# A change to a kernel

A Trainium2 kernel in raw Bass. Each change is traced through the code before it is run; then its result is given, and at the end why.

## The inputs

From the reference program:

~~~python
D_MODEL = 2048
BATCH = 1
SEQ = 256
DEPTH = 2
SB_HEADS = 8
SB_HEAD_DIM = 128
SB_WIDTH = SB_HEADS * SB_HEAD_DIM
GLA_HEADS = 4
GLA_KEY_DIM = 128
GLA_VAL_DIM = 256
GLA_KEY_WIDTH = GLA_HEADS * GLA_KEY_DIM
GLA_VAL_WIDTH = GLA_HEADS * GLA_VAL_DIM
GLA_GATE_RANK = 16
GLA_GATE_NORM = 16.0
GLA_CHUNK = 64
MLA_HEADS = 16
MLA_Q_RANK = 512
MLA_KV_RANK = 512
MLA_NOPE_DIM = 128
MLA_ROPE_DIM = 64
MLA_V_DIM = 128
MLA_WIDTH = MLA_HEADS * MLA_V_DIM
ROPE_THETA = 10000.0
Q_BLOCK = 128
NORM_EPS = 1e-6
EVEN_SIZES = (SB_WIDTH, SB_WIDTH, SB_WIDTH, SB_WIDTH,
              GLA_KEY_WIDTH, GLA_KEY_WIDTH, GLA_VAL_WIDTH, GLA_VAL_WIDTH, GLA_GATE_RANK)
EVEN_IN = sum(EVEN_SIZES)
EVEN_MIX = SB_WIDTH + GLA_VAL_WIDTH
ODD_SIZES = (MLA_Q_RANK, MLA_KV_RANK, MLA_ROPE_DIM, MLA_WIDTH)
ODD_IN = sum(ODD_SIZES)
N_EVEN = (DEPTH + 1) // 2
N_ODD = DEPTH // 2
kernel_name = 'hybrid_stickbreak_gla_mla_trunk'
_drawn_inputs = setup_inputs
def setup_inputs(seed: int = 0) -> dict:
    key = jax.random.key(seed)
    ks = jax.random.split(key, 20)
    f32 = jnp.float32
    def dense(k, shape, fan_in):
        return jax.random.normal(k, shape, f32) * (fan_in ** -0.5)
    def gain(k, shape):
        return 1.0 + 0.02 * jax.random.normal(k, shape, f32)
    x = jax.random.normal(ks[0], (BATCH, SEQ, D_MODEL), f32)
    offset = jax.random.randint(ks[1], (BATCH, 1), 0, 1024, dtype=jnp.int32)
    positions = jnp.arange(SEQ, dtype=jnp.int32)[None, :] + offset
    return {
        'x': x,
        'positions': positions,
        'ln_even': gain(ks[2], (N_EVEN, D_MODEL)),
        'w_in_even': dense(ks[3], (N_EVEN, D_MODEL, EVEN_IN), D_MODEL),
        'gla_alpha_up': dense(ks[4], (N_EVEN, GLA_GATE_RANK, GLA_KEY_WIDTH), GLA_GATE_RANK),
        'gla_alpha_bias': 0.1 * jax.random.normal(ks[5], (N_EVEN, GLA_KEY_WIDTH), f32),
        'gla_norm': gain(ks[6], (N_EVEN, GLA_VAL_DIM)),
        'w_out_even': dense(ks[7], (N_EVEN, EVEN_MIX, D_MODEL), EVEN_MIX),
        'ln_odd': gain(ks[8], (N_ODD, D_MODEL)),
        'w_in_odd': dense(ks[9], (N_ODD, D_MODEL, ODD_IN), D_MODEL),
        'q_norm': gain(ks[10], (N_ODD, MLA_Q_RANK)),
        'w_q_up': dense(ks[11], (N_ODD, MLA_Q_RANK, MLA_HEADS * (MLA_NOPE_DIM + MLA_ROPE_DIM)), MLA_Q_RANK),
        'kv_norm': gain(ks[12], (N_ODD, MLA_KV_RANK)),
        'w_kv_up': dense(ks[13], (N_ODD, MLA_KV_RANK, MLA_HEADS * (MLA_NOPE_DIM + MLA_V_DIM)), MLA_KV_RANK),
        'w_out_odd': dense(ks[14], (N_ODD, MLA_WIDTH, D_MODEL), MLA_WIDTH),
        'final_norm': gain(ks[15], (D_MODEL,)),
    }
def setup_inputs(seed=0):
    import zlib
    import numpy as np
    out = dict(_drawn_inputs(seed))
    spreads = {}
    factors = {'ln_even': 3.121,
     'gla_alpha_bias': 3.44,
     'gla_norm': 7.119,
     'ln_odd': 8.0,
     'q_norm': 8.0,
     'kv_norm': 8.0,
     'final_norm': 2.743}
    for name, (base, spread) in spreads.items():
        noise = np.random.default_rng([zlib.crc32(name.encode()), seed]).standard_normal(out[name].shape)
        drawn = base * np.exp(spread * noise) if base else spread * noise
        out[name] = jnp.asarray(drawn.astype(out[name].dtype))
    for name, factor in factors.items():
        out[name] = (out[name] * factor).astype(out[name].dtype)
    return out
~~~

## The kernel

This version passes the check below. Parts that the changes do not touch are left out, as marked.

~~~python
from contextlib import ExitStack
import numpy as np
import concourse.bass as bass
from concourse import mybir
from concourse.alu_op_type import AluOpType as ALU
ACT = mybir.ActivationFunctionType
F32 = mybir.dt.float32
F32R = mybir.dt.float32r
I32 = mybir.dt.int32
P = 128
D = 2048
T = 2
KT = D // P
# ... lines 14 to 21 left out
GR = 16
ROPE = 64
QH = DH + ROPE
LAT = 512
# ... lines 26 to 39 left out
O_KR, O_GATE = 2 * LAT, 2 * LAT + ROPE
B_GQK, B_SBQK, B_MIX, B_OUT0, B_LAT, B_GATE, B_MLA, B_OUT1 = 0, 2, 6, 14, 18, 20, 24, 28
C_GQK, C_SBQK, C_MIX, C_OUT0, C_LAT, C_GATE, C_MLA = 0, 2, 6, 14, 18, 20, 24
C_OUT1 = C_MLA + 2 * PAIRS
# ... lines 44 to 55 left out
def pieces_through(c, part="even"):
    if part == "up":
        return c * 2 + (NP * B_MLA - 2 * C_MLA + 2)
    b0 = {"even": B_GQK - C_GQK, "gate": B_GATE - C_GATE, "out": B_OUT1 - C_OUT1}[part]
    return c * NP + (NP * b0 + NP)
# ... lines 61 to 68 left out
def build(nc, x, positions, ln_even, w_in_even, gla_alpha_up, gla_alpha_bias, gla_norm, w_out_even,
# ... lines 70 to 76 left out
    with ExitStack() as ctx:
        def sb(name, shape, dt=F32):
            return ctx.enter_context(nc.sbuf_tensor(name, shape, dt))
        def sem(name):
            return ctx.enter_context(nc.semaphore(name))
        ps = ctx.enter_context(nc.psum_tensor("ps", [P, 8, CW], F32))
# ... lines 83 to 86 left out
        narrow_hi, narrow_lo = narrow[:, 0:KT * ROPE], narrow[:, KT * ROPE:]
        a_hi = sb("a_hi", [P, KT, T * P], F32R)
        a_lo = sb("a_lo", [P, KT, T * P], F32R)
        xs = sb("xs", [P, T, D])
        ys = sb("ys", [P, T, D])
        even = sb("even", [P, 10240])
        work = sb("work", [P, 2048 + 3584])
        qk_t = even[:, 0:4096].rearrange("p (h q) -> p h q", h=2 * SBH)
        gqk_t = even[:, 4096:6144].rearrange("p (e t n) -> p e t n", e=2, t=T)
        g_q, g_k = even[:, 4096:5120], even[:, 5120:6144]
        k_both = even[:, 9728:10240]
        vals = even[:, 6144:10240].rearrange("p (t n) -> p t n", t=T)
        kr_raw = even[:, 5120:6144]
        kr_two_parts = narrow[:, :].rearrange("p (k a n) -> p k a n", k=KT, a=2)
# ... lines 101 to 117 stand in the diff
        sq_junk = work[:, 4096:4608]
        ga_raw = work[:, 3072:3072 + KT * GR]
        ga_two_parts = narrow[:, 0:KT * 2 * GR].rearrange("p (k a n) -> p k a n", k=KT, a=2)
        ga_hi, ga_lo = ga_two_parts[:, :, 0, :], ga_two_parts[:, :, 1, :]
        g_b = work[:, 2048:3072]
        g_u = work[:, 3072:4096]
        att = work[:, 4096:5120]
        att_x = work[:, 5120:5632]
        g_bias = work[:, 4096:4608]
        alpha_raw = work[0:6 * GR, 4608:5120]
        alpha_parts = narrow[0:6 * GR, 1024:1536]
# ... lines 129 to 131 left out
        tri_r, one_r = narrow_hi[:, 768:896], narrow_hi[:, 896:1024]
        s_hi, s_lo = ([w[:, 0:512], w[:, 512:768]] for w in (narrow_hi, narrow_lo))
# ... lines 134 to 168 left out
        x_landed = [sem(f"x_landed{n}") for n in range(4 * T)]
        gains_landed, bias_landed, alpha_landed, gla_g_landed = (sem(n) for n in ("gains_landed", "bias_landed", "alpha_landed", "gla_g_landed"))
        first_gains_landed, zeros_ready = sem("first_gains_landed"), sem("zeros_ready")
        x_half_landed = [sem(f"x_half_landed{t}") for t in range(T)]
        half_landed, half_hi, half_lo, first_hi = sem("half_landed"), sem("half_hi"), sem("half_lo"), sem("first_hi")
        pos_landed, fin_landed = sem("pos_landed"), sem("fin_landed")
        raw_landed = [sem(f"raw_landed{s}") for s in range(RAW)]
        hi_ready, lo_ready, piece_used = sem("hi_ready"), sem("lo_ready"), sem("piece_used")
        evac_a, evac_d = sem("evac_a"), sem("evac_d")
        t_done, t_free_a, t_free_d = sem("t_done"), sem("t_free_a"), sem("t_free_d")
        consts, pool_seq = sem("consts"), sem("pool_seq")
        gain_done, gain_ready = sem("gain_done"), sem("gain_ready")
        sq_ready, ms_ready, rstd_ready = sem("sq_ready"), sem("ms_ready"), sem("rstd_ready")
        silu_ready = sem("silu_ready")
        res_added = sem("res_added")
        ga_landed, ga_ready, gat_done, gat_ready, u_done, u_ready = (sem(n) for n in ("ga_landed", "ga_ready", "gat_done", "gat_ready", "u_done", "u_ready"))
        alpha_hi_ready, alpha_ready = sem("alpha_hi_ready"), sem("alpha_ready")
        ua_ready, ue_ready, g_ready, b_done, b_ready = (sem(n) for n in ("ua_ready", "ue_ready", "g_ready", "b_done", "b_ready"))
        gd_ready, ge_ready, gq_ready, lev_done, lev_copied = (sem(n) for n in ("gd_ready", "ge_ready", "gq_ready", "lev_done", "lev_copied"))
        att_ready, go_done, gy_ready, gg_ready = (sem(n) for n in ("att_ready", "go_done", "gy_ready", "gg_ready"))
        k_turned, v_written, v_turned = sem("k_turned"), sem("v_written"), sem("v_turned")
        sk_ready, sz_done, sabs_ready, sexp_ready, slog_ready, ssp_ready, ssel_ready = (sem(n) for n in ("sk_ready", "sz_done", "sabs_ready", "sexp_ready", "slog_ready", "ssp_ready", "ssel_ready"))
        sarg_done, sw_ready, swm_ready, sy_done, sy_ready = (sem(n) for n in ("sarg_done", "sw_ready", "swm_ready", "sy_done", "sy_ready"))
        ones_ready, shi_ready, slo_ready = sem("ones_ready"), sem("shi_ready"), sem("slo_ready")
        ang_ready, trig_ready = sem("ang_ready"), sem("trig_ready")
# ... lines 194 to 199 stand in the diff
            sem(n) for n in ("sc_done", "sc_max", "nmx_ready", "p_ready", "rinv_ready", "my_done", "my_ready"))
        res_gained, fin_a, fin_d, out_written = (sem(n) for n in ("res_gained", "fin_a", "fin_d", "out_written"))
        HW = CW // 2
        TAIL = 3 * CW
        def tail_half(i):
            return slice(TAIL + HW * i, TAIL + HW * i + HW)
        def halves(v, L):
            w = v.rearrange("p (m a l) -> p m a l", a=2, l=L)
            return w[:, :, 0, :], w[:, :, 1, :]
        def query_raw(s):
            heads = raw[:, s, 0:PK * 2 * QH].rearrange("p (g n) -> p g n", n=QH)
# ... lines 211 to 217 left out
        def _(sp):
# ... lines 219 to 225 left out
            def x_quarter(s):
                cols = slice(CW * s, CW * s + CW)
# ... lines 228 to 248 left out
            sp.dma_start(g_bias, gla_alpha_bias.to_broadcast([P, GH * DH])).then_inc(bias_landed, 16)
            for r in range(6):
                sp.dma_start(alpha_raw[GR * r:GR * r + GR, :], gla_alpha_up[0]).then_inc(alpha_landed, 16)
            sp.dma_start(gla_g[:, :], gla_norm.to_broadcast([P, GV])).then_inc(gla_g_landed, 16)
# ... lines 253 to 278 left out
            sp.dma_start(fin_g, final_norm.rearrange("(a d) -> a d", a=1).to_broadcast([P, D])).then_inc(fin_landed, 16)
# ... lines 280 to 290 left out
        def _(pool):
# ... lines 292 to 348 left out
            for c in (C1, C2, C3):
                step(g.tensor_scalar(turn, red[:, :, :, :], c, None, ALU.mult))
                step(g.tensor_tensor(ang[:, :, :, :], ang[:, :, :, :], turn, ALU.subtract))
# ... lines 352 to 360 left out
            for lev in range(8):
                L = P >> lev
# ... lines 363 to 368 left out
                ref = b0[:, :, L - 1:L].to_broadcast([P, GH * T * P // (2 * L), L])
                g.tensor_tensor(e0, ref, b0, ALU.subtract).then_inc(gd_ready, 1)
# ... lines 371 to 375 left out
                else:
                    g.tensor_tensor(e1, b1, ref, ALU.subtract).then_inc(gd_ready, 1)
# ... lines 378 to 388 left out
            def two_heads(i, turned=False):
                for par in range(2):
                    g.tensor_copy(k_head[par], even[:, bass.ds(i * 512 + (2048 + 256 * par), 256)]).then_inc(sk_ready, 1)
# ... lines 392 to 409 left out
            for n in range(2):
                pool.wait_ge(silu_ready, 4 + n)
                pool.wait_ge(evac_a, C_MIX + 6 + 2 * n)
                for t in range(T):
                    v = ys[:, t, SBH * DH + CW * n:SBH * DH + CW * n + CW].rearrange("p (h e) -> p h e", h=2)
                    g.tensor_tensor(v, v, gla_g[:, :].unsqueeze(1).to_broadcast([P, 2, GV]), ALU.mult).then_inc(gg_ready, 1)
            inverse_root(16, 24, GV, 2 + 8)
            def add_residual(c0, n):
                pool.wait_ge(evac_a, c0 + n + 1)
# ... lines 419 to 424 left out
                step(g.tensor_tensor(ssum[:, dst:dst + 2], v[:, :, 0], v[:, :, 1], ALU.add))
            g.tensor_tensor(ident_two[:, :], ident[:, 0:ROPE], ident[:, ROPE:P], ALU.add).then_inc(consts, 1)
            pool.sem_inc(res_added, 2)
            for n in range(4):
                add_residual(C_OUT0, n)
            stream_sums(24, 2)
            inverse_root(2, 4, D, None)
            for t in range(T):
                g.tensor_copy(cos4[:, t, :, :], cos_[:, t, 0, :].unsqueeze(1).to_broadcast([P, 4, ROPE // 2]))
                g.tensor_copy(sin4[:, t, 0:2, :], sin_[:, t, 1, :].unsqueeze(1).to_broadcast([P, 2, ROPE // 2]))
                g.tensor_copy(sin4[:, t, 2:4, :], sin_[:, t, 0, :].unsqueeze(1).to_broadcast([P, 2, ROPE // 2])).then_inc(table_ready, 1)
# ... lines 436 to 442 stand in the diff
            g.tensor_tensor(m2[:, :, 0:h2], kr_tok[:, :, h2:], sin_[:, :, 0, :], ALU.mult)
            g.tensor_tensor(m2[:, :, h2:], kr_tok[:, :, 0:h2], sin_[:, :, 1, :], ALU.mult).then_inc(rope_seq, 1)
            pool.wait_ge(rope_seq, 1)
            for h in range(2):
                g.tensor_tensor(kr_two[:, :, :, h, :], m1.rearrange("p t (a c) -> p t a c", a=2), m2.rearrange("p t (a c) -> p t a c", a=2),
                                ALU.add).then_inc(kr_roped, 1)
            inverse_root(4, 8, LAT, 22)
            pool.wait_ge(rstd_ready, 4)
            for n in range(4):
                kind, t = divmod(n, T)
                part = lat[:, t, LAT * kind:LAT * kind + LAT]
                g.tensor_scalar(part, part, rstd[:, 4 + n:5 + n], None, ALU.mult).then_inc(lat_ready, 1)
            with pool.Fori(0, PAIRS) as p:
                pool.wait_ge(evac_d, p * 2 + (C_MLA + 1))
                g.tensor_tensor(q_rot, q_cos, q_sin, ALU.add).then_inc(rope_seq, 1)
# ... lines 458 to 473 left out
        def _(act):
            a = nc.scalar
            def high_part(ring, s, w):
                if w != PK * 2 * QH:
                    return a.activation(w_hi[:, ring, 0:w], raw[:, s, 0:w], ACT.Copy)
                nope, rope = query_raw(s)
                a.activation(query_nope(w_hi, ring), nope, ACT.Copy)
                a.activation(query_rope(w_hi, ring)[:, 0, :, :, :], rope[:, 0, :, :, :], ACT.Copy)
                return a.activation(query_rope(w_hi, ring)[:, 1, :, :, :], rope[:, 1, :, :, :], ACT.Copy)
            def piece(b, s, w=FULL):
                act.wait_ge(piece_used, b * NP + (s - RING + 1))
# ... lines 485 to 492 left out
            def evac(par, c, dst, scale=1.0, func=ACT.Copy, part="even"):
                act.wait_ge(piece_used, pieces_through(c, part))
                a.activation(dst, ps[:, 2 * par, :][:, 0:dst.shape[-1]], func, scale=scale).then_inc(evac_a, 1)
            def prep(us, gain=None):
                def step(s, banks=(0, 1)):
                    for bank in banks:
                        act.wait_ge(t_done, 2 * us[s] + bank + 1)
                        k = 4 * s + 2 * bank
                        if gain is None:
                            ins = a.activation(a_hi[:, k:k + 2, :], ps[:, 4 + bank, :].rearrange("p (k n) -> p k n", k=2), ACT.Copy)
                        else:
                            for kk in range(2):
                                ins = a.activation(a_hi[:, k + kk, :], ps[:, 4 + bank, 256 * kk:256 * kk + 256], ACT.Copy,
# ... lines 506 to 514 left out
            for half in range(2):
                for t in range(T):
                    cols = slice(HW * half, HW * half + HW)
# ... lines 518 to 521 left out
            a.activation(w_hi[:, 0, 0:CW], raw[:, 0, 0:CW], ACT.Copy).then_inc(half_hi, 1)
            act.wait_ge(gain_ready, 1)
            act.wait_ge(t_done, 1)
            for kk in range(2):
                a.activation(a_hi[:, kk, :], ps[:, 4, 256 * kk:256 * kk + 256], ACT.Copy,
                             scale=gain_t[:, kk:kk + 1]).then_inc(t_free_a if kk else first_hi, 1)
            act.wait_ge(raw_landed[0], 16)
            a.activation(w_hi[:, 0, CW:], raw[:, 0, CW:], ACT.Copy).then_inc(hi_ready, 1)
            x_prep(0, (1,))
            for s in range(1, RING):
# ... lines 532 to 534 left out
                a.activation(w_hi[:, s, :], raw[:, s, :], ACT.Copy).then_inc(hi_ready, 1)
            def gates_split():
                act.wait_ge(ga_landed, 16)
                a.activation(ga_hi, ga_raw.rearrange("p (k n) -> p k n", k=KT), ACT.Copy).then_inc(ga_ready, 1)
# ... lines 539 to 542 left out
            def heads_out(c):
# ... lines 544 to 546 left out
                a.activation(dst, ps[:, 4, :].rearrange("p (h q) -> p h q", h=2), ACT.Copy, scale=scale).then_inc(t_free_a, 1)
# ... lines 548 to 552 left out
            def alpha_high():
                act.wait_ge(alpha_landed, 16 * 6)
                a.activation(alpha_parts, alpha_raw, ACT.Copy).then_inc(alpha_hi_ready, 1)
# ... lines 556 to 560 left out
            for c in range(C_MIX):
# ... lines 562 to 570 left out
                evac(par, c, stg[par][:, 0, :], r0)
# ... lines 572 to 578 left out
            def two_heads(i, between=None, turned=False):
                ahead(i * 2 + B_MIX, between=between)
                evac(0, i * 2 + C_MIX, vals[:, 0, bass.ds(i * CW, CW)], r0)
                a.preload_act_table_set("natural_log_exp_and_others")
                if turned:
                    act.wait_ge(evac_d, i * 2 + (C_MIX + 1))
# ... lines 585 to 594 left out
                for par in range(2):
                    act.wait_ge(ssel_ready, i * 2 + (par + 1))
                    a.activation(s_hi[par], sp_[par], ACT.Copy).then_inc(shi_ready, 1)
# ... lines 598 to 603 left out
                evac(1, i * 2 + (C_MIX + 1), ys[:, 0, bass.ds(i * CW, CW)], r0, ACT.Silu)
                act.wait_ge(evac_d, i * 2 + (C_MIX + 2))
# ... lines 606 to 609 left out
            a.activation(tri_r, neg_tri[:, :], ACT.Copy).then_inc(ones_ready, 1)
            a.activation(one_r, neg_one[:, :], ACT.Copy).then_inc(ones_ready, 1)
# ... lines 612 to 621 left out
            def outputs(b, c, added, plans, part="even", end=False):
                for n, plan in enumerate(plans):
# ... lines 624 to 628 left out
                    evac(n % 2, c + n, stg[n % 2][:, 0, :], part=part)
            def stream_squares(n, c, added, a0):
                def fn():
                    act.wait_ge(res_added, n + 3 + added)
                    act.wait_ge(evac_d, c + n + 1)
# ... lines 634 to 647 left out
            evac(0, C_LAT, lat[:, 0, 0:CW], r1)
            def kr_weights():
                act.wait_ge(kr_landed, 16)
                a.activation(kr_hi, kr_raw.rearrange("p (k n) -> p k n", k=KT), ACT.Copy).then_inc(krw_ready, 1)
            ahead(B_LAT + 1, between={4: [kr_weights]})
            evac(1, C_LAT + 1, lat[:, 0, CW:2 * CW], r1)
            def latent_squares():
                act.wait_ge(evac_a, C_GATE)
                act.wait_ge(evac_d, C_GATE)
                for n in range(4):
                    kind, t = divmod(n, T)
                    squares(lat[:, t, CW * kind:CW * kind + CW], ssum[:, 4 + n:5 + n], sq_junk)
            def kr_taken():
                act.wait_ge(kr_done, 1)
# ... lines 662 to 673 stand in the diff
                ahead(B_GATE + n, following=UP if n == 3 else FULL, between=between)
                cols = slice(CW * n, CW * n + CW)
                evac(n % 2, C_GATE + n, ys[:, 0, cols], r1, ACT.Silu, part="gate")
                act.wait_ge(evac_d, C_GATE + n + 1)
                a.activation(ys[:, 1, cols], ys[:, 1, cols], ACT.Silu).then_inc(silu_ready, 1)
            act.wait_ge(rstd_ready, 4)
            z_prep = prep(STEPS_Z)
            def softmax(p):
                act.wait_ge(nmx_ready, p + 1)
                for t in (1, 0):
                    for h in range(2):
                        cols = (slice(0, P), slice(P, 384))[t]
# ... lines 686 to 688 left out
            def weights_out(p):
                act.wait_ge(t_done, 2 * U_LAST + 1 if p is None else p * 2 + (2 * (U_MLA - 1) + 1))
                a.activation(p_t[:, 0, :], ps[:, 4, 0:384], ACT.Copy).then_inc(t_free_a, 1)
            def turn_of(i, par, first=False, last=False):
                p = i * 2 + par
                nxt = (FULL,) * 4 if last else UP
                def up_piece(k):
                    act.wait_ge(piece_used, p * 4 + (NP * B_MLA + 4 + k - (RING - 1)))
                    s = 4 * (1 - par) + k
                    act.wait_ge(raw_landed[s], i * 16 + (16 * (B_MLA + 1) + (16 if par else 0)))
                    high_part(k, s, nxt[k]).then_inc(hi_ready, 1)
# ... lines 700 to 709 stand in the diff
                if not first:
                    weights_out(p)
                up_piece(3)
            turn_of(0, 0, first=True)
            turn_of(0, 1)
            with act.Fori(1, PAIRS // 2 - 1) as i:
                turn_of(i, 0)
                turn_of(i, 1)
            turn_of(PAIRS // 2 - 1, 0)
            turn_of(PAIRS // 2 - 1, 1, last=True)
            z_prep(0)
            softmax(PAIRS - 1)
            outputs(B_OUT1, C_OUT1, 4, (
# ... lines 723 to 725 left out
                {3: [stream_squares(2, C_OUT1, 4, 32)]}), part="out", end=True)
            for t in range(T):
# ... lines 728 to 732 left out
                for n, part in enumerate((xs[:, t, 2 * CW:3 * CW], xs[:, t, CW + HW:2 * CW])):
                    a.activation(part, part, ACT.Copy, scale=rstd[:, 8 + t:9 + t]).then_inc(fin_a, 1)
                    act.wait_ge(fin_a, 2 * t + n + 1)
                    act.dma_start(out_d[t][:, 2 * CW:3 * CW] if n == 0 else out_d[t][:, CW + HW:2 * CW], part).then_inc(out_written, 16)
        @block.vector
        def _(dve):
            v = nc.vector
            def low_part(ring, s, w):
                if w != PK * 2 * QH:
                    return v.tensor_tensor(w_lo[:, ring, 0:w], raw[:, s, 0:w], w_hi[:, ring, 0:w].bitcast(F32), ALU.subtract)
                nope, rope = query_raw(s)
                v.tensor_tensor(query_nope(w_lo, ring), nope, query_nope(w_hi, ring).bitcast(F32), ALU.subtract)
                for kk in range(PK):
                    ins = v.tensor_tensor(query_rope(w_lo, ring)[:, kk, :, :, :], rope[:, kk, :, :, :],
                                          query_rope(w_hi, ring)[:, kk, :, :, :].bitcast(F32), ALU.subtract)
# ... lines 748 to 757 left out
            def evac(par, c, dst, scale, part="even"):
                dve.wait_ge(piece_used, pieces_through(c, part))
                v.tensor_scalar(dst, ps[:, 2 * par + 1, :][:, 0:dst.shape[-1]], scale, None, ALU.mult).then_inc(evac_d, 1)
            def prep(us, gain=None):
                def step(s, banks=(0, 1)):
                    for bank in banks:
                        k = 4 * s + 2 * bank
                        dve.wait_ge(t_free_a, freed(us[s]) + bank + 1)
                        if gain is None:
                            ins = v.tensor_tensor(a_lo[:, k:k + 2, :], ps[:, 4 + bank, :].rearrange("p (k n) -> p k n", k=2),
                                                  a_hi[:, k:k + 2, :].bitcast(F32), ALU.subtract)
                        else:
                            for kk in range(2):
                                ins = v.scalar_tensor_tensor(
                                    out=a_lo[:, k + kk, :], in0=ps[:, 4 + bank, 256 * kk:256 * kk + 256],
                                    scalar=gain_t[:, gain + k + kk:gain + k + kk + 1],
                                    in1=a_hi[:, k + kk, :].bitcast(F32), op0=ALU.mult, op1=ALU.subtract)
# ... lines 775 to 781 left out
            v.tensor_tensor(w_lo[:, 0, 0:CW], raw[:, 0, 0:CW], w_hi[:, 0, 0:CW].bitcast(F32), ALU.subtract).then_inc(half_lo, 1)
# ... lines 783 to 785 left out
            v.tensor_tensor(w_lo[:, 0, CW:], raw[:, 0, CW:], w_hi[:, 0, CW:].bitcast(F32), ALU.subtract).then_inc(lo_ready, 1)
# ... lines 787 to 791 left out
            def gates_split():
# ... lines 793 to 795 left out
                v.tensor_tensor(ga_lo, ga_raw.rearrange("p (k n) -> p k n", k=KT), ga_hi.bitcast(F32), ALU.subtract).then_inc(ga_ready, 1)
            r0, r1 = rstd[:, 0:1], rstd[:, 1:2]
            def decayed(lev):
                L = P >> lev
# ... lines 800 to 815 left out
            def copied(lev):
# ... lines 817 to 821 left out
                L = P >> lev
                dve.wait_ge(consts, 9)
                dve.wait_ge(lev_done, levels_done(lev + 1))
                for t in range(T):
                    dve.wait_ge(lev_copied, levels_copied(lev) + t)
                    v.copy_predicated(att[:, 512 * t:512 * t + 512].rearrange("p (h b a l) -> p h b a l", h=GH, a=2, l=L)[:, :, :, 1, :],
                                      masks[:, lev - 1, t, :].bitcast(I32).rearrange("p (b l) -> p b l", l=L).unsqueeze(1).to_broadcast([P, GH, P // (2 * L), L]),
# ... lines 829 to 834 left out
            def alpha_low():
                rows = slice(4 * GR, 6 * GR)
                dve.wait_ge(alpha_hi_ready, 1)
                v.tensor_tensor(alpha_parts[rows, :], alpha_raw[rows, :], alpha_parts[rows, :].bitcast(F32), ALU.subtract).then_inc(alpha_ready, 1)
            def gates_taken():
# ... lines 840 to 844 left out
                v.tensor_tensor(ga_parts[2 * GR:4 * GR, :], down, ga_parts[0:2 * GR, :].bitcast(F32), ALU.subtract).then_inc(gat_ready, 1)
# ... lines 846 to 853 left out
            def log_gates():
                dve.wait_ge(ue_ready, 2)
                v.scalar_tensor_tensor(out=g_u, in0=g_u, scalar=0.0, in1=g_e2, op0=ALU.min, op1=ALU.subtract).then_inc(g_ready, 1)
# ... lines 857 to 860 left out
            for c in range(C_MIX):
# ... lines 862 to 870 left out
                evac(par, c, stg[par][:, 1, :], r1)
# ... lines 872 to 877 left out
            def two_heads(i, between=None):
                ahead(i * 2 + B_MIX, between=between)
                evac(0, i * 2 + C_MIX, vals[:, 1, bass.ds(i * CW, CW)], r1)
# ... lines 881 to 888 left out
                def keys_rest():
                    for par in range(2):
                        dve.wait_ge(shi_ready, i * 2 + (par + 1))
                        v.tensor_tensor(s_lo[par], sp_[par], s_hi[par].bitcast(F32), ALU.subtract).then_inc(slo_ready, 1)
                ahead(i * 2 + (B_MIX + 1), between={2: [keys_rest]})
                evac(1, i * 2 + (C_MIX + 1), ys[:, 1, bass.ds(i * CW, CW)], r1)
                dve.wait_ge(silu_ready, 2)
                dve.wait_ge(evac_a, C_MIX + 2)
                dve.wait_ge(silu_ready, i + 1)
                dve.wait_ge(evac_a, i * 2 + C_MIX)
# ... lines 899 to 914 left out
            def outputs(b, c, plans, part="even", end=False):
                for n, plan in enumerate(plans):
# ... lines 917 to 920 left out
                    dve.wait_ge(piece_used, pieces_through(c + n, part))
                    dst = xs[:, 1, CW * n:CW * n + CW]
                    v.tensor_tensor(dst, dst, ps[:, 2 * (n % 2) + 1, :], ALU.add).then_inc(evac_d, 1)
# ... lines 924 to 931 left out
            evac(0, C_LAT, lat[:, 1, 0:CW], r1)
            def kr_weights():
                dve.wait_ge(krw_ready, 1)
                v.tensor_tensor(kr_lo, kr_raw.rearrange("p (k n) -> p k n", k=KT), kr_hi.bitcast(F32), ALU.subtract).then_inc(krw_ready, 1)
            ahead(B_LAT + 1, between={5: [kr_weights]})
            evac(1, C_LAT + 1, lat[:, 1, CW:2 * CW], r1)
            def kr_scaled():
                dve.wait_ge(kr_back, 1)
                for t in range(T):
                    v.tensor_scalar(kr_tok[:, t, :], ps[:, 7, 256 + ROPE * t:256 + ROPE * t + ROPE], rstd[:, 2 + t:3 + t],
                                    None, ALU.mult).then_inc(kr_evac, 1)
# ... lines 943 to 950 stand in the diff
                ahead(B_GATE + n, following=UP if n == 3 else FULL, between=between)
                evac(n % 2, C_GATE + n, ys[:, 1, CW * n:CW * n + CW], r1, part="gate")
            dve.wait_ge(rstd_ready, 4)
            def weighted(i, par):
                dve.wait_ge(my_done, i * 4 + (2 * par + 2))
                for h in range(2):
                    for t in range(T):
                        y = ys[:, t, bass.ds(i * (4 * DH) + (2 * par + h) * DH, DH)]
                        v.scalar_tensor_tensor(out=y, in0=ps[:, 3, (2 * h + t) * DH:(2 * h + t + 1) * DH],
                                               scalar=rinv[:, 2 * h + t:2 * h + t + 1], in1=y,
                                               op0=ALU.mult, op1=ALU.mult).then_inc(my_ready, 1)
# ... lines 962 to 969 left out
            def masked(p):
                for t in (1, 0):
                    dve.wait_ge(sc_done, p * 2 + (2 - t))
                    v.memset(idle[:, t:t + 1], 0.0)
                    for h in range(2):
                        cols = (slice(0, P), slice(P, 384))[t]
# ... lines 976 to 978 left out
                dve.wait_ge(sc_max, p * 4 + 4)
                v.tensor_scalar(nmx[:, :], mx[:, :], -MLA_SCALE, None, ALU.mult).then_inc(nmx_ready, 1)
            def turn_of(i, par, before=None, older=None, last=False):
                p = i * 2 + par
                nxt = (FULL,) * 4 if last else UP
                def up_piece(k):
                    dve.wait_ge(hi_ready, p * 4 + (NP * B_MLA + 5 + k))
                    low_part(k, 4 * (1 - par) + k, nxt[k]).then_inc(lo_ready, 1)
                if before is not None:
                    masked(p - 1)
                if older is not None:
# ... lines 990 to 1004 stand in the diff
                up_piece(3)
            dve.wait_ge(consts, 11)
            dve.wait_ge(table_out, 2)
            turn_of(0, 0)
            turn_of(0, 1, before=(0, 0))
            with dve.Fori(1, PAIRS // 2 - 1) as i:
                turn_of(i, 0, before=(i - 1, 1), older=(i - 1, 0))
                turn_of(i, 1, before=(i, 0), older=(i - 1, 1))
            i = PAIRS // 2 - 1
            turn_of(i, 0, before=(i - 1, 1), older=(i - 1, 0))
            turn_of(i, 1, before=(i, 0), older=(i - 1, 1), last=True)
# ... lines 1016 to 1022 left out
            outputs(B_OUT1, C_OUT1, (
                {1: [lambda: z_prep(1)], 2: [lambda: weights_out(PAIRS, last=True)], 3: [lambda: z_prep(2)], 4: [last_weighted], 5: [lambda: z_prep(3)]},
                {}, {}, {}), part="out", end=True)
# ... lines 1026 to 1052 left out
        def _(pe):
            m = nc.tensor
            def project(n0, c, par, wait=True, tiles=NP, k0=0, s0=0, n=CW, before=None, close=True, opened=False):
                if wait:
                    pe.wait_ge(evac_a, c - 1)
                    pe.wait_ge(evac_d, c - 1)
                for j in range(tiles):
# ... lines 1060 to 1063 left out
                    for kk in range(PK):
# ... lines 1065 to 1067 left out
                        for t in range(T):
                            acc = ps[:, 2 * par + t, 0:n]
                            tok = slice(t * P, t * P + P)
                            m.matmul(acc, a_hi[:, k, tok], hi, start=first, stop=False)
                            m.matmul(acc, a_hi[:, k, tok], lo, start=False, stop=False)
                            ins = m.matmul(acc, a_lo[:, k, tok], hi, start=False, stop=last)
                    ins.then_inc(piece_used, 1)
# ... lines 1075 to 1103 left out
            def both_parts(out_, n, ks):
                for k in ks:
                    w = narrow[:, 2 * n * k:2 * n * k + 2 * n]
                    m.matmul(out_, w, a_hi[:, k, :], start=k == 0, stop=False)
                    ins = m.matmul(out_, w, a_lo[:, k, :], start=False, stop=k == KT - 1)
# ... lines 1109 to 1136 left out
            def opening_first():
                def products(a, w, kk):
                    for t in range(T):
                        ins = m.matmul(ps[:, t, :], a[:, kk, t * P:t * P + P], w[:, 0, kk * CW:kk * CW + CW],
                                       start=kk == 0 and a is a_hi and w is w_hi, stop=False)
# ... lines 1142 to 1144 left out
                products(a_hi, w_hi, 0)
                pe.wait_ge(half_lo, 1)
                products(a_hi, w_lo, 0)
# ... lines 1148 to 1150 left out
                products(a_hi, w_hi, 1)
                pe.wait_ge(t_free_d, 1)
                for kk in range(PK):
                    products(a_lo, w_hi, kk)
                pe.wait_ge(lo_ready, 1)
                products(a_hi, w_lo, 1).then_inc(piece_used, 1)
            def opening_piece(j):
                products = [(PK * j + kk, slice(kk * CW, kk * CW + CW), t) for kk in range(PK) for t in range(T)]
                accs = [ps[:, t, :] for t in range(T)]
                toks = [slice(t * P, t * P + P) for t in range(T)]
                pe.wait_ge(hi_ready, j + 1)
                pe.wait_ge(t_free_a, j + 1)
                for k, w, t in products:
                    m.matmul(accs[t], a_hi[:, k, toks[t]], w_hi[:, j, w], start=False, stop=False)
                pe.wait_ge(lo_ready, j + 1)
                for k, w, t in products:
                    m.matmul(accs[t], a_hi[:, k, toks[t]], w_lo[:, j, w], start=False, stop=False)
                pe.wait_ge(t_free_d, j + 1)
                for k, w, t in products:
                    ins = m.matmul(accs[t], a_lo[:, k, toks[t]], w_hi[:, j, w], start=False, stop=False)
                ins.then_inc(piece_used, 1)
            def heads_transposed(c, par, u):
                pe.wait_ge(evac_a, c + 1)
                pe.wait_ge(evac_d, c + 1)
# ... lines 1175 to 1196 left out
            def level(lev):
# ... lines 1198 to 1213 left out
                L = P >> lev
                pe.wait_ge(gq_ready, 3 * lev + 2)
                pe.wait_ge(lev_copied, levels_copied(lev))
                for h in range(GH):
                    apart = 512 + P * (GH - 1 - 2 * h)
                    o = 3072 + P * h
                    queries = work[:, o:o + 2 * apart].rearrange("p (t n) -> p t n", t=T)[:, :, 0:P].rearrange("p t (b a l) -> p t b a l", a=2, l=L)
                    ins = m.matmul(ps[:, 6 + lev % 2, :].rearrange("p (t h n) -> p t h n", t=T, h=GH)[:, :, h, :],
                                   k_both[:, P * h:P * h + P], queries[:, :, :, 1, :], start=True, stop=True)
# ... lines 1223 to 1250 left out
            def two_heads(i, before=None):
                project(i * (2 * NP) + NP * B_MIX, i * 2 + C_MIX, 0, before=before)
                pe.wait_ge(lev_copied, levels_copied(8))
                for h in range(2):
                    pe.wait_ge(sk_ready, i * 2 + (h + 1))
                    ins = m.matmul(ps[:, 6, 256 * h:256 * h + 256], k_head[h][:, 0:P], even[:, bass.ds(i * 512 + 256 * h, 256)],
                                   start=h == 0, stop=True, skip_group_check=True)
                ins.then_inc(sz_done, 1)
                for h in range(2):
                    ins = m.matmul(ps[:, 7, P * h:P * h + P], k_head[h][:, P:2 * P], even[:, bass.ds(i * 512 + (256 * h + P), P)],
                                   start=h == 0, stop=True, skip_group_check=True)
                ins.then_inc(sz_done, 1)
                def later_keys():
# ... lines 1264 to 1266 left out
                    for s in (s_hi, s_lo):
                        m.matmul(first_block_later, one_r, s[1], start=False, stop=False, skip_group_check=True)
                        for par in range(2):
                            ins = m.matmul(ps[:, 6 + par, 0:512 - 256 * par], tri_r, s[par], start=False, stop=s is s_lo, skip_group_check=True)
# ... lines 1271 to 1274 left out
                for par in range(2):
                    pe.wait_ge(sy_ready, i * 2 + (par + 1))
                    pe.wait_ge(evac_d, i * 2 + (C_MIX + 1))
# ... lines 1278 to 1285 left out
            def heads_out(t):
                for h in range(GH):
                    o = ps[:, 2 + 4 * t + h // 2, GV * (h % 2):GV * (h % 2) + GV]
                    vc = slice(SBH * DH + GV * h, SBH * DH + GV * h + GV)
# ... lines 1290 to 1301 left out
            pe.wait_ge(evac_a, C_MIX + 7)
            pe.wait_ge(evac_d, C_MIX + 7)
            heads_out(1)
            pe.wait_ge(evac_a, C_MIX + 8)
            pe.wait_ge(evac_d, C_MIX + 8)
# ... lines 1307 to 1317 left out
            def last_chunk(n0, c):
                project(n0, c, 1, tiles=NP // 2, close=False)
                for t in range(T):
                    acc = ps[:, 2 + t, :]
                    tok = slice(t * P, t * P + P)
                    for j in range(NP // 2, NP):
                        s = j % RING
                        pe.wait_ge(lo_ready, n0 + (j + 1))
                        for kk in range(PK):
                            k = PK * j + kk
                            hi, lo = w_hi[:, s, kk * CW:kk * CW + CW], w_lo[:, s, kk * CW:kk * CW + CW]
                            m.matmul(acc, a_hi[:, k, tok], hi, start=False, stop=False)
                            m.matmul(acc, a_hi[:, k, tok], lo, start=False, stop=False)
                            ins = m.matmul(acc, a_lo[:, k, tok], hi, start=False, stop=k == KT - 1)
                    ins.then_inc(tail_done, 1)
            x1_steps = steps_from(U_PREP1)
            def x1_early(j):
                if j in (2, 4, 6):
                    n = j // 2 - 1
                    pe.wait_ge(res_added, n + 3)
                    pe.wait_ge(evac_d, C_OUT0 + n + 1)
                    transpose_step(x1_steps[n], n, xs)
            out_projection(B_OUT0, C_OUT0, (prepared(steps_from(U_PREPY), ys, y_ready, first=False), None, None, x1_early))
            def x1_last(j):
                if j == 2:
                    pe.wait_ge(res_added, 6)
                    pe.wait_ge(evac_d, C_OUT0 + 4)
# ... lines 1345 to 1377 left out
            def exact(out_, hi, lo, k, first, last, skip=False):
                m.matmul(out_, hi, a_hi[:, k, :], start=first, stop=False, skip_group_check=skip)
                m.matmul(out_, lo, a_hi[:, k, :], start=False, stop=False, skip_group_check=skip)
                return m.matmul(out_, hi, a_lo[:, k, :], start=False, stop=last, skip_group_check=skip)
            def projections(i, par, outputs_before=True):
                p = i * 2 + par
                pe.wait_ge(evac_a, p * 2 + (C_MLA - 1))
                pe.wait_ge(evac_d, p * 2 + (C_MLA - 1))
                for j in range(2):
# ... lines 1387 to 1393 left out
                    ins.then_inc(piece_used, 1)
                pe.wait_ge(evac_a, p * 2 + C_MLA)
                pe.wait_ge(evac_d, p * 2 + C_MLA)
# ... lines 1397 to 1405 left out
                ins.then_inc(kt_done, 1)
                if outputs_before:
                    pe.wait_ge(my_ready, p * 4 - 4)
                for j in (2, 3):
                    for k, hi, lo in kv_piece(j):
                        for t in range(T):
                            o, tok = ps[:, 3, 256 * t:256 * t + 256], slice(P * t, P * t + P)
                            m.matmul(o, a_hi[:, k, tok], hi[:, :, DH:], start=k == 4 and t == 0, stop=False, skip_group_check=True)
                            m.matmul(o, a_hi[:, k, tok], lo[:, :, DH:], start=False, stop=False, skip_group_check=True)
                            ins = m.matmul(o, a_lo[:, k, tok], hi[:, :, DH:], start=False, stop=k == 7, skip_group_check=True)
                    ins.then_inc(piece_used, 1)
# ... lines 1417 to 1425 left out
            def values_mixed(i, par, before=freed(U_MLA)):
                p = i * 2 + par
                for h in range(2):
                    if h == 0:
                        pe.wait_ge(t_free_a, p + (before + 1))
                    else:
                        pe.wait_ge(t_free_d, p + (before + 1))
                    o = ps[:, 3, 2 * DH * h:2 * DH * h + 2 * DH]
                    vh = slice(DH * h, DH * h + DH)
                    m.matmul(o[:, 0:DH], p_t[:, h, 0:P], v_tok[par][:, 0, vh], start=True, stop=True)
                    m.matmul(o[:, DH:2 * DH], p_t[:, h, P:2 * P], v_tok[par][:, 0, vh], start=True, stop=False)
                    m.matmul(o[:, DH:2 * DH], p_t[:, h, 2 * P:3 * P], v_tok[par][:, 1, vh], start=False, stop=True).then_inc(my_done, 1)
            def scores(i, par):
                p = i * 2 + par
                pe.wait_ge(evac_a, p * 2 + (C_MLA + 1))
                pe.wait_ge(evac_d, p * 2 + (C_MLA + 2))
# ... lines 1442 to 1454 stand in the diff
                transpose_step(STEPS_Z[s], s, ys)
            def turn_of(i, par, j, first=False, last=False):
                projections(i, par, outputs_before=not first)
                weights_transposed(j, 1 - par)
                scores(i, par)
                if last:
                    z_step(0)
                pe.wait_ge(evac_a, (i * 2 + par) * 2 + (C_MLA + 2))
                values_mixed(j, 1 - par)
            projections(0, 0, outputs_before=False)
            pe.wait_ge(krl_ready, 4)
# ... lines 1466 to 1502 left out
~~~

## The check

Each version is built for the chip and then run in the instruction-level simulator with its race detector on. The run must end, and the outputs must be finite and agree with the reference within bounds. A version can fail by a data race, a semaphore race, a deadlock, NaN or inf, wrong values, a read of memory that it has not written, or a refusal by the build. The simulator fills memory that was never written with NaN and refuses most reads of bytes that still belong to an earlier tile.

## Change 1, to the kernel above

~~~diff
--- before.py
+++ after.py
@@ -101,17 +101,18 @@
         kr_hi, kr_lo = kr_two_parts[:, :, 0, :], kr_two_parts[:, :, 1, :]
         lat = even[:, 0:2048].rearrange("p (t n) -> p t n", t=T)
         fin_g = even[:, 0:2048]
-        qn_t = even[:, 5888:6400]
-        kn_t = even[:, 6400:6912]
+        qn_first, kn_first = (even[:, o:o + 256].rearrange("p (h n) -> p h n", h=2) for o in (5888, 6144))
+        qn_hi, qn_lo = (w[:, 9, :].rearrange("p (h n) -> p h n", h=2) for w in (a_hi, a_lo))
+        kn_hi, kn_lo = (w[:, 10:12, :].rearrange("p h n -> p (h n)") for w in (a_hi, a_lo))
+        qr_parts = a_hi[:, 12:14, :]
         q_cos, q_sin, q_rot = even[:, 5120:5376], even[:, 5376:5632], even[:, 6912:7168]
         rows_c, rows_s = even[:, 2304:2560], even[:, 2560:2816]
         kr_two = even[:, 2816:3072].rearrange("p (t a h n) -> p t a h n", t=T, a=2, h=2)
         v_tok = [even[:, 7424 + 512 * i:7936 + 512 * i].rearrange("p (t n) -> p t n", t=T) for i in range(2)]
         cos4 = even[:, 8448:8704].rearrange("p (t b n) -> p t b n", t=T, b=4)
         sin4 = even[:, 8704:8960].rearrange("p (t b n) -> p t b n", t=T, b=4)
-        kz_hi = narrow_hi[:, 0:2 * T * P].rearrange("p (h q) -> p h q", h=2)
+        kr_both = narrow_hi[:, 0:T * P]
         kz_lo = narrow_lo[:, 0:2 * T * P].rearrange("p (h q) -> p h q", h=2)
-        qr_hi, qr_lo = a_hi[:, 2 * LAT // P, :], a_lo[:, 2 * LAT // P, :]
         p_t = even[:, 9472:10240].rearrange("p (h q) -> p h q", h=2)
         stg = [work[:, 1024 * i:1024 * i + 1024].rearrange("p (t n) -> p t n", t=T) for i in range(2)]
         junk = work[:, 0:2048]
@@ -194,6 +195,7 @@
         kr_landed, krw_ready, kr_done, kr_out, kr_back, kr_evac, kr_roped, krt_done, krt_ready, krz_clear = (
             sem(n) for n in ("kr_landed", "krw_ready", "kr_done", "kr_out", "kr_back", "kr_evac", "kr_roped", "krt_done", "krt_ready", "krz_clear"))
         rope_seq, qr_taken, qr_ready, kt_done = (sem(n) for n in ("rope_seq", "qr_taken", "qr_ready", "kt_done"))
+        qn_hi_ready, kn_hi_ready = sem("qn_hi_ready"), sem("kn_hi_ready")
         lat_ready, table_ready, table_out, krl_ready = (sem(n) for n in ("lat_ready", "table_ready", "table_out", "krl_ready"))
         tail_done, tail_added, pre_ready, stat_seq, stat_ready = (sem(n) for n in ("tail_done", "tail_added", "pre_ready", "stat_seq", "stat_ready"))
         sc_done, sc_max, nmx_ready, p_ready, rinv_ready, my_done, my_ready = (
@@ -436,7 +438,6 @@
             m1, m2 = (m.rearrange("p (t n) -> p t n", t=T) for m in (rope_m1[:, 0:T * ROPE], rope_m2[:, 0:T * ROPE]))
             h2 = ROPE // 2
             pool.wait_ge(kr_done, 1)
-            g.memset(kz_hi.bitcast(F32), 0.0).then_inc(krz_clear, 1)
             g.memset(kz_lo.bitcast(F32), 0.0).then_inc(krz_clear, 1)
             pool.wait_ge(kr_evac, 2)
             g.tensor_tensor(m1, kr_tok, cos_[:, :, :, :].rearrange("p t a c -> p t (a c)"), ALU.mult)
@@ -662,12 +663,9 @@
                 a.activation(kr_t, ps[:, 7, 0:T * P], ACT.Copy).then_inc(kr_out, 1)
             def kr_turned():
                 act.wait_ge(krt_done, 1)
-                act.wait_ge(krz_clear, 2)
                 a.activation(rows_c, ps[:, 6, T * P:2 * T * P], ACT.Copy).then_inc(table_out, 1)
                 a.activation(rows_s, ps[:, 7, 0:T * P], ACT.Copy).then_inc(table_out, 1)
-                for q in range(4):
-                    rows = slice(32 * q, 32 * q + 32)
-                    a.activation(kz_hi[rows, q % 2, :], ps[rows, 6, 0:T * P], ACT.Copy).then_inc(krt_ready, 1)
+                a.activation(kr_both, ps[:, 6, 0:T * P], ACT.Copy).then_inc(krt_ready, 1)
             lat_prep = prep((U_LAT, U_LAT + 1), 32)
             plans = ({1: [latent_squares], 4: [kr_taken]}, {}, {2: [kr_turned]}, {2: [lambda: lat_prep(0)], 4: [lambda: lat_prep(1)]})
             for n, between in enumerate(plans):
@@ -700,10 +698,15 @@
                 if not first:
                     softmax(p - 1)
                 up_piece(0)
-                evac(0, p * 2 + C_MLA, qn_t, part="up")
+                act.wait_ge(piece_used, pieces_through(p * 2 + C_MLA, "up"))
+                queries = ps[:, 0, :].rearrange("p (h t n) -> p h t n", h=2, t=T)
+                a.activation(qn_hi, queries[:, :, 1, :], ACT.Copy).then_inc(qn_hi_ready, 1)
+                a.activation(qn_first, queries[:, :, 0, :], ACT.Copy).then_inc(evac_a, 1)
                 up_piece(1)
                 act.wait_ge(rope_seq, p + 2)
-                a.activation(qr_hi, q_rot, ACT.Copy).then_inc(qr_taken, 1)
+                a.activation(qr_parts, q_rot.unsqueeze(1).to_broadcast([P, 2, T * P]), ACT.Copy).then_inc(qr_taken, 1)
+                act.wait_ge(kt_done, p + 1)
+                a.activation(kn_hi, ps[:, 2, :], ACT.Copy).then_inc(kn_hi_ready, 1)
                 up_piece(2)
                 act.wait_ge(piece_used, pieces_through(p * 2 + (C_MLA + 1), "up"))
                 a.activation(v_tok[par].rearrange("p t n -> p (t n)"), ps[:, 3, :], ACT.Copy).then_inc(evac_a, 1)
@@ -943,8 +946,9 @@
             def kr_rest():
                 for q in range(4):
                     rows = slice(32 * q, 32 * q + 32)
-                    dve.wait_ge(krt_ready, 4)
-                    v.tensor_tensor(kz_lo[rows, q % 2, :], ps[rows, 6, 0:T * P], kz_hi[rows, q % 2, :].bitcast(F32), ALU.subtract).then_inc(krl_ready, 1)
+                    dve.wait_ge(krt_ready, 1)
+                    dve.wait_ge(krz_clear, 1)
+                    v.tensor_tensor(kz_lo[rows, q % 2, :], ps[rows, 6, 0:T * P], kr_both[rows, :].bitcast(F32), ALU.subtract).then_inc(krl_ready, 1)
             lat_prep = prep((U_LAT, U_LAT + 1), 32)
             plans = ({}, {1: [kr_scaled]}, {4: [kr_rest]}, {2: [lambda: lat_prep(0)], 4: [lambda: lat_prep(1)]})
             for n, between in enumerate(plans):
@@ -990,15 +994,22 @@
                     dve.wait_ge(rinv_ready, p - 1)
                     weighted(*older)
                 up_piece(0)
+                dve.wait_ge(qn_hi_ready, p + 1)
+                v.tensor_tensor(qn_lo, ps[:, 0, :].rearrange("p (h t n) -> p h t n", h=2, t=T)[:, :, 1, :], qn_hi.bitcast(F32), ALU.subtract)
                 dve.wait_ge(piece_used, pieces_through(p * 2 + C_MLA, "up"))
                 v.tensor_tensor(q_cos, ps[:, 1, 0:T * P], rows_c, ALU.mult)
                 v.tensor_tensor(q_sin[0:ROPE, :], ps[ROPE:P, 1, 0:T * P], rows_s[ROPE:P, :], ALU.mult)
                 v.tensor_tensor(q_sin[ROPE:P, :], ps[0:ROPE, 1, 0:T * P], rows_s[0:ROPE, :], ALU.mult).then_inc(evac_d, 1)
                 up_piece(1)
                 dve.wait_ge(qr_taken, p + 1)
-                v.tensor_tensor(qr_lo, q_rot, qr_hi.bitcast(F32), ALU.subtract).then_inc(qr_ready, 1)
+                for q in range(4):
+                    own, other = slice(32 * q, 32 * q + 32), slice(32 * (q ^ 1), 32 * (q ^ 1) + 32)
+                    ins = v.tensor_tensor(qr_parts[other, q % 2, :], q_rot[own, :], qr_parts[own, q % 2, :].bitcast(F32), ALU.subtract)
+                ins.then_inc(qr_ready, 1)
                 dve.wait_ge(kt_done, p + 1)
-                v.tensor_copy(kn_t, ps[:, 2, :]).then_inc(evac_d, 1)
+                v.tensor_copy(kn_first, ps[:, 2, :].rearrange("p (h t n) -> p h t n", h=2, t=T)[:, :, 0, :])
+                dve.wait_ge(kn_hi_ready, p + 1)
+                v.tensor_tensor(kn_lo, ps[:, 2, :], kn_hi.bitcast(F32), ALU.subtract).then_inc(evac_d, 1)
                 up_piece(2)
                 if before is not None:
                     weights_out(p)
@@ -1442,13 +1453,17 @@
                 pe.wait_ge(qr_ready, p + 1)
                 for t in (1, 0):
                     n, tok = P * (t + 1), slice(P * t, P * t + P)
-                    o = ps[:, 7 - t, 0:2 * n]
-                    m.matmul(o, qr_hi[:, tok], kz_hi[:, :, 0:n], start=True, stop=False, skip_group_check=True)
-                    m.matmul(o, qr_hi[:, tok], kz_lo[:, :, 0:n], start=False, stop=False, skip_group_check=True)
-                    m.matmul(o, qr_lo[:, tok], kz_hi[:, :, 0:n], start=False, stop=False, skip_group_check=True)
                     for h in range(2):
-                        ins = m.matmul(o[:, n * h:n * h + n], qn_t[:, 256 * h + P * t:256 * h + P * t + P], kn_t[:, 256 * h:256 * h + n],
-                                       start=False, stop=True, skip_group_check=True)
+                        o = ps[:, 7 - t, n * h:n * h + n]
+                        m.matmul(o, qr_parts[:, h, tok], kr_both[:, 0:n], start=h == 0, stop=False, skip_group_check=True)
+                        m.matmul(o, qr_parts[:, h, tok], kz_lo[:, h, 0:n], start=False, stop=False, skip_group_check=True)
+                        if t:
+                            keys_hi, keys_lo = kn_hi[:, 256 * h:256 * h + n], kn_lo[:, 256 * h:256 * h + n]
+                            m.matmul(o, qn_hi[:, h, :], keys_hi, start=False, stop=False, skip_group_check=True)
+                            m.matmul(o, qn_hi[:, h, :], keys_lo, start=False, stop=False, skip_group_check=True)
+                            ins = m.matmul(o, qn_lo[:, h, :], keys_hi, start=False, stop=True, skip_group_check=True)
+                        else:
+                            ins = m.matmul(o, qn_first[:, h, :], kn_first[:, h, :], start=False, stop=True, skip_group_check=True)
                     ins.then_inc(sc_done, 1)
             def z_step(s):
                 pe.wait_ge(my_ready, PAIRS * (s + 1))
~~~

### Trace

1. Hunks in order.
   - Views: `qn_first`/`kn_first` take `even` 5888:6144 and 6144:6400. `qn_hi/lo` take chunk 9 of `a_hi`/`a_lo`, `kn_hi/lo` chunks 10 and 11, `qr_parts` chunks 12 and 13 of `a_hi`. `kr_both` is `narrow_hi` 0:256, and `kz_hi` goes.
   - Semaphores: `qn_hi_ready` and `kn_hi_ready` are new.
   - Pool: the `kz_hi` memset goes, so `krz_clear` totals 1.
   - ACT `kr_turned`: the wait `krz_clear, 2` goes; one copy of bank 6 gives `krt_ready` 1.
   - ACT `turn_of`: two reads of bank 0, a doubled copy of `q_rot`, a read of bank 2.
   - DVE `kr_rest`: waits become `krt_ready, 1` and `krz_clear, 1`.
   - DVE `turn_of`: `qn_lo` from bank 0, four quadrant subtractions, `kn_first` and `kn_lo` from bank 2.
   - PE `scores`: a group per head in bank `7 - t`.

2. Space. `narrow_hi` is 1024 wide, so `kr_both` fits. Chunks 9 to 13 are below 16. The two `even` views together equal the old `qn_t` range, and `q_cos`/`q_sin` end at 5632. Nothing grows except two semaphores.

3. Are chunks 9 to 13 free during the pairs? The latents occupy eight chunks (`2 * LAT / 128`), and the printed value products use `k == 4` to 7. Gate projections read all 16 chunks earlier. The first `qn_hi` write waits `pieces_through(C_MLA, "up")` = NP*B_MLA + 2, two pieces beyond the gates, and matmuls complete in program order. At the end, `z_prep(2)` and `z_prep(3)` write chunks 8 to 15, from transposes that stand after the last `scores` in the printed PE flow. That reuse is ordered.

4. Rope algebra. The layout of `kr_two` is (a, h, n) with 32 columns, so quadrant q holds half a = q//2 for head q%2, and the key halves are duplicated over h.
   - q=0 writes `qr_parts[32:64, 0]` from rows 0:32. q=1 writes `[0:32, 1]` from rows 32:64. q=2 and q=3 do the same in the upper quadrants.
   - For head 0, quadrants 0 and 2 hold the high part and quadrants 1 and 3 the low part of the same half. `kr_both` holds the same keys in both, so one product gives hi·hi plus lo·hi.
   - `kz_lo[:, h]` is nonzero only where q%2 equals h, so it adds hi·lo and multiplies the low parts by zero.
   The same three products result as before.

5. Do the four subtractions disturb each other? Each reads quadrant q of copy q%2 and writes quadrant q^1 of that copy. The quadrants written in copy 0 are 1 and 3, those read 0 and 2; copy 1 is the reverse. No element is both read and written. Both SBUF inputs start in the same quadrant, so the Trainium skill's hang condition on differing input quadrants is not met. An output on another quadrant already occurs in `q_sin`.

6. Removed waits. `krz_clear, 2` on ACT guarded the memset of `kz_hi`, which is gone. `kr_both` still overwrites key weights in `narrow`, but ACT has passed `act.wait_ge(kr_done, 1)` in `kr_taken`. The DVE write of `kz_lo` waits directly for the single remaining clear. PE's `krl_ready, 4` covers `kz_lo`, and `kr_both` through `krt_ready`. Whether an omitted line waits for the old totals 4 or 2 is not visible.

7. Can `scores` see every operand? PE waits `evac_a` 2p+C_MLA+1, which `qn_first` raises after `qn_hi`. It waits `evac_d` 2p+C_MLA+2, which `kn_lo` raises after `qn_lo` and `kn_first` on the same strict-FIFO engine. `kn_lo` follows `kn_hi_ready, p + 1`, so `kn_hi` is covered too. `qr_ready, p + 1` covers `qr_parts`. Each engine still adds two evacuation increments per pair: totals hold for p=0, p=1 and p=PAIRS-1.

8. Overwrites in the next pair. Projections of p+1 wait `evac_a` and `evac_d` at 2p+C_MLA+1. The DVE increment comes from the second `q_sin`, after `qn_lo`, so bank 0 is free. Bank 2 waits for 2p+C_MLA+2, after `kn_lo` and hence `kn_hi`. `kn_hi` of p+1 follows `kt_done`, which PE raises after `scores(p)`. `qr_parts` of p+1 follow `rope_seq`, itself behind `evac_d` of p+1.

9. Does the new ACT wait on `kt_done` close a cycle? It stands before `up_piece(2)`. The weights for pair p were prepared in turn p-1, and `kt_done` needs only those plus `evac` counts of p-1. For p=0 the weights come from the preceding gate stage. DVE waits `kn_hi_ready` after raising the evacuation that Pool needs; ACT waits for Pool's `rope_seq`, then gives `qr_taken`, then `kn_hi`. Every edge points backward.

10. PSUM groups. For t=1 in bank 6, h=0 starts and clears the bank's written-bits; h=1 uses columns 256:512 without start, finds clear bits and overwrites on its first matmul, then adds. For t=0 the columns are 0:128 and 128:256 of bank 7. The columns are disjoint, and the value products already use this idiom (`start=k == 4 and t == 0`). Shapes agree: [128,128] stationary, n moving columns.

11. Do ACT and DVE read one bank at once? `qn_hi` raises `qn_hi_ready`, then ACT goes on to read bank 0 for `qn_first` while DVE reads bank 0 for `qn_lo`. Both engines also wait `kt_done, p + 1` and then read bank 2, ACT for `kn_hi`, DVE for `kn_first`. Nothing orders either pair. The Trainium skill's page on PSUM says a ScalarE read against a VectorE read in the same bank and quadrant collides on the chip, with wrong data. As memory accesses they are read against read, with no byte written, so a conventional race is absent. Whether this simulator counts two readers of a bank as a conflict is not decided by any printed line; this remains open.

12. Numerics. The t=1 content scores go from fp32 to hi·hi + hi·lo + lo·hi, the split that `project` and `exact` use here. The dropped lo·lo term is of second order. The t=0 scores keep fp32.

13. Weighing. Dataflow, counts, algebra and bank reuse hold. The riskiest new accesses are the concurrent bank 0 and bank 2 reads. No line orders them, so a detector that counts reader pairs would report B at the first pair; a detector of read-write conflicts has nothing to report. Since both accesses only read, a pass is the likelier forecast. The riskiest new write, `kn_hi`, is ordered for its consumer by `dve.wait_ge(kn_hi_ready, p + 1)` before the `evac_d` increment.

Verdict before the run: it passes the check (chance of passing: 64 in 100).

### Result

The version failed with a data race.

~~~text
PsumBankConflict: PSUM bank conflict (core 0): DVE READ(ps) and the earlier Activation READ(ps) both use PSUM bank 0, partitions 0-31, and nothing orders them: the earlier instruction is Activation instruction #373 and engine DVE is only synchronized with Activation instructions through #372.
Prior Instruction I-2142 : ACT Activation out=[dt.float32@even_set+5888:[[10240, 128], [1, 256]]] in=[dt.float32@ps_set:[[4096, 128], [256, 2], [1, 128]], 0, 1, 0] func=ActivationFunctionType.Copy  update:S[evac_a]++1
Current Instruction I-3281 : DVE TensorTensor wait:S[qn_hi_ready]>=1 out=[dt.float32r@a_lo_set+2304:[[4096, 128], [1, 256]]] in=[dt.float32@ps_set+128:[[4096, 128], [256, 2], [1, 128]], dt.float32@a_hi_set+2304:[[4096, 128], [1, 256]]] op=AluOpType.subtract 
~~~

## Trying a fix

Step 11 found it: Activation #373 is the `qn_first` read of bank 0, while DVE's `qn_lo` read, released by `qn_hi_ready`, knows only #372. Put `qn_first` before `qn_hi`; for bank 2, the same slip, let `kn_first` follow the `kn_hi_ready` wait.

~~~diff
--- before.py
+++ after.py
@@ -701,6 +701,6 @@
                 act.wait_ge(piece_used, pieces_through(p * 2 + C_MLA, "up"))
                 queries = ps[:, 0, :].rearrange("p (h t n) -> p h t n", h=2, t=T)
+                a.activation(qn_first, queries[:, :, 0, :], ACT.Copy).then_inc(evac_a, 1)
                 a.activation(qn_hi, queries[:, :, 1, :], ACT.Copy).then_inc(qn_hi_ready, 1)
-                a.activation(qn_first, queries[:, :, 0, :], ACT.Copy).then_inc(evac_a, 1)
                 up_piece(1)
                 act.wait_ge(rope_seq, p + 2)
@@ -1008,6 +1008,6 @@
                 ins.then_inc(qr_ready, 1)
                 dve.wait_ge(kt_done, p + 1)
+                dve.wait_ge(kn_hi_ready, p + 1)
                 v.tensor_copy(kn_first, ps[:, 2, :].rearrange("p (h t n) -> p h t n", h=2, t=T)[:, :, 0, :])
-                dve.wait_ge(kn_hi_ready, p + 1)
                 v.tensor_tensor(kn_lo, ps[:, 2, :], kn_hi.bitcast(F32), ALU.subtract).then_inc(evac_d, 1)
                 up_piece(2)
~~~

Each ready semaphore now comes from ACT's last read of its bank, before DVE's first, so both pairs are ordered. Counts and space are unchanged. `evac_a` now precedes `qn_hi`, but PE's reuse of bank 0 also waits `evac_d`, raised after `qn_lo`; `scores` reaches `qn_hi` through `kn_lo`. No wait is added and none changes place with an increment, so no cycle arises. The remaining risk is a fault beyond the first pair or in left-out lines that the early stop hid. Chance of passing: 83 in 100.

The patched version passed the check.

The pass confirms that both pairs of reads are ordered; the patched version was not run on a chip. The patch cures the fault with no added wait or semaphore. It gives up the overlap of ACT's `qn_first` copy with `qn_lo`, and of `kn_hi` with `kn_first`. The bank 2 hunk is not proven by itself: no run had the bank 0 hunk alone, and the failing run stopped before bank 2.

## Why change 1 failed

The rule that decides the case is in the message: two different engines use one bank and quadrant, here both to read, and nothing orders them. The Trainium skill's PSUM page has the chip's side of it: two different engines that access one bank and quadrant at the same time collide, reads against reads included, even at disjoint columns. Before the change the query and key evacuations kept to it by sharing no bank: ACT read bank 0, DVE banks 1 and 2.

On a chip, if the reads overlap, that page reports `PSUM_COLLISION`, status 1004 and mostly wrong data in the readers. That overlap on this kernel was not run.

The trace in hindsight. Step 11 found both unordered pairs and cited the page that calls them a collision, then left it open: "Whether this simulator counts two readers of a bank as a conflict is not decided by any printed line". Step 13 turned that into a pass: "Since both accesses only read, a pass is the likelier forecast." It assumed, unchecked, that the checker follows memory-race rules, although the PSUM page includes reads against reads. Step 13's "a detector of read-write conflicts has nothing to report" weighed the wrong detector.

Step 7 followed `evac_a` and `evac_d` to PE, which reads the results; the same look at which increment DVE's first read of each bank waits for would have shown what the patched version had to reorder.

To carry over. When a change makes two engines access the same bank and quadrant of PSUM, check that each pair of their accesses is ordered: the wait before the later one must cover the earlier one itself, not only an instruction in front of it. This holds for two reads too, even at disjoint columns.
